# A change to a kernel

A Trainium2 kernel in raw Bass. Each change is traced through the code before it is run; then its result is given, and at the end why.

## The inputs

From the reference program:

~~~python
D_MODEL = 1024
BATCH = 1
SEQ = 512
DEPTH = 2
HEAD_DIM = 64
BLOCK = 128
A_Q_HEADS = 8
A_KV_HEADS = 2
A_WINDOW = 128
B_Q_HEADS = 8
B_KV_HEADS = 2
CMP_LEN = 32
CMP_STRIDE = 16
CMP_HIDDEN = 128
SLC_LEN = 64
N_SLC = 16
N_LOCAL_SLC = 2
B_WINDOW = 512
D_FF = 2816
CONV_WIDTH = 3
ROPE_THETA = 10000.0
EPS = 1e-6
TINY = 1e-30
A_WIDTH = A_Q_HEADS * HEAD_DIM
A_KV_WIDTH = A_KV_HEADS * HEAD_DIM
B_WIDTH = B_Q_HEADS * HEAD_DIM
B_KV_WIDTH = B_KV_HEADS * HEAD_DIM
N_NSA_GATES = 3 * B_Q_HEADS
IN_SIZES = (A_WIDTH, A_KV_WIDTH, A_KV_WIDTH,
            B_WIDTH, B_KV_WIDTH, B_KV_WIDTH, B_KV_WIDTH, B_KV_WIDTH, B_KV_WIDTH, B_KV_WIDTH,
            N_NSA_GATES, D_MODEL, D_MODEL)
IN_COLS = sum(IN_SIZES)
SSM_HEAD_DIM = 64
SSM_HEADS = D_MODEL // SSM_HEAD_DIM
SSM_WIDTH = SSM_HEADS * SSM_HEAD_DIM
SSM_GROUPS = 2
SSM_STATE = 128
SSM_CONV = 7
SSM_CHUNK = 128
ATTN_HEAD_DIM = 64
ATTN_HEADS = D_MODEL // ATTN_HEAD_DIM
ATTN_KV_HEADS = ATTN_HEADS // 4
WINDOW = 128
def setup_inputs(seed=0):
    out = dict(first_inputs(seed))
    for name, value in second_inputs(seed + 1).items():
        if name != "x":
            out[name + "_2"] = value
    return out
def setup_inputs(seed=0):
    import zlib
    import numpy as np
    out = dict(_drawn_inputs(seed))
    spreads = {}
    factors = {'cmp_b1': 3.645,
     'ffn_conv_b': 4.15,
     'conv_b_2': 8.0,
     'd_skip_2': 2.67,
     'attn_sink_2': 8.0,
     'ffn_conv_b_2': 8.0,
     'rel_bias_2': 2.743}
    for name, (base, spread) in spreads.items():
        noise = np.random.default_rng([zlib.crc32(name.encode()), seed]).standard_normal(out[name].shape)
        drawn = base * np.exp(spread * noise) if base else spread * noise
        out[name] = __import__('jax').numpy.asarray(drawn.astype(out[name].dtype))
    for name, factor in factors.items():
        out[name] = (out[name] * factor).astype(out[name].dtype)
    return out
~~~

## The kernel

This version passes the check below. Parts that the changes do not touch are left out, as marked.

~~~python
from contextlib import ExitStack
import concourse.bass as bass
import numpy as np
from concourse import mybir
F32 = mybir.dt.float32
F32R = mybir.dt.float32r
I32 = mybir.dt.int32
ALU = mybir.AluOpType
ACT = mybir.ActivationFunctionType
AX = mybir.AxisListType
P = 128
S = 512
NB = S // P
D = 1024
DT = D // P
HD = 64
# ... lines 17 to 31 left out
N_SLOTS = N_TILES + 1
# ... lines 33 to 42 left out
class Stage:
    def __init__(self, sem, name, known):
        self.sem, self.name, self.known = sem, name, known
        self.count, self.i, self.per, self.layer = 0, 0, 0, 0
    def begin(self, layer):
        self.layer, self.count = layer * self.known.get((self.name, "total"), 1), 0
    def end(self):
        self.known[self.name, "total"] = self.count
    def tick(self):
        self.count += 1
        return self.sem, 1
    def so_far(self):
        return self.sem, self.layer + self.i * self.per + self.count
    def mark(self, key):
        self.known[self.name, key] = (self.count, self.per)
    def at(self, layer, key, i=0):
        count, per = self.known.get((self.name, key), (1, 1))
        return self.sem, layer * self.known.get((self.name, "total"), 1) + i * per + count
def rolled(eng, n, body, stages, peel=0):
    starts = [s.count for s in stages]
    for s, start in zip(stages, starts):
        s.per = s.known.get((s.name, "per", start), 1)
    for i in range(peel):
        for s, start in zip(stages, starts):
            s.count = start
            s.i = i
        body(i)
    with eng.Fori(peel, n) as i:
        for s, start in zip(stages, starts):
            s.count, s.i = start, i
        body(i)
    for s, start in zip(stages, starts):
        per = s.count - start
        s.known[s.name, "per", start] = per
        s.count, s.i, s.per = start + n * per, 0, 0
STAGES = """in1_act in1_pe in1_dve cmp_dve cmp_pe cmp_act att1_pe att1_act att1_dve gate1_act osplit_act
osplit_dve br_dve br_act out1_act up1_act up1_dve down1_act post_dve in2_act in2_pe in2_dve conv_act
conv_dve z_act z_dve tok_pe tok_act att2_pe att2_act att2_dve ssd_pe ssd_act ssd_dve ysplit_act
ysplit_dve out2_dve up2_act up2_dve down2_dve once_dve once_act once_pe""".split()
POST = [0, 1, 2, 3, 4, 5] + list(range(8, 17))
POST2 = [2, 3, 12]
PAR1 = 16 * 5
SSD = [(d, c if d == 0 else NB - 1 - c, g) for d in range(2) for c in range(NB) for g in range(2)]
def first_chunk(d, c):
    return c == (0 if d == 0 else NB - 1)
def last_chunk(d, c):
    return c == (NB - 1 if d == 0 else 0)
# ... lines 90 to 95 left out
def build(nc, a, known):
    with ExitStack() as ctx:
        sems = {n: ctx.enter_context(nc.semaphore(n)) for n in STAGES}
        st = {n: Stage(s, n, known) for n, s in sems.items()}
        def norm_stages(name):
            return {k: Stage(ctx.enter_context(nc.semaphore(f"{name}_{k}")), f"{name}_{k}", known)
                    for k in ("sq", "pe", "rs", "dve", "hi")}
        norm = {n: norm_stages(n) for n in ("pre1", "post1", "fpre1", "fpost1", "pre2", "grp2", "fpre2", "last")}
        sem = {n: ctx.enter_context(nc.semaphore(n)) for n in
               ("raw0", "raw1", "w_split", "tile_used", "consts", "x_in", "par1", "par2", "v_out", "v_in", "y_out", "layer_done",
                "slot_taken", "scores_seen", "swapped")}
# ... lines 107 to 113 left out
        HH = fixed("HH", [P, DT, S], F32R)
        HL = fixed("HL", [P, DT, S], F32R)
# ... lines 116 to 133 left out
        def reg(name, kb, shape, dt=F32, base=None):
            return nc.alloc_sbuf_tensor_at(name, shape, dt, offset=(region if base is None else base) + int(kb * 1024))
# ... lines 136 to 144 left out
        G = reg("G", 36, [P, 16, S])
        W1C = reg("W1C", 36, [P, 2, 16, P])
        NP1 = reg("NP1", 68, [P, 8, S])
# ... lines 148 to 150 left out
        PTS1 = reg("PTS1", 84, [P, 2, S])
# ... lines 152 to 171 left out
        XBC = reg("XBC", 0, [P, 12, S])
        Z = reg("Z", 24, [P, DT, S])
        Q2 = reg("Q2", 40, [P, DT, S])
        K2 = reg("K2", 56, [P, 2, S])
        V2 = reg("V2", 60, [P, NB, 2 * P])
        BIAS = reg("BIAS", 64, [P, 16, 3 * P])
        NP2 = reg("NP2", 88, [P, 8, S])
# ... lines 179 to 186 stand in the diff
        A2 = reg("A2", 76, [P, 2, 8, P])
        MM = reg("MM", 84, [P, 2, 8, P])
        CE = reg("CE", 92, [P, 2, 8, P])
# ... lines 190 to 216 left out
        B = [ctx.enter_context(nc.psum_tensor(f"bank{k}", [P, S], F32)) for k in range(8)]
        def used(ph, l, n):
            return l * N_SLOTS + (ph * DEPTH * N_SLOTS + CREDIT + n + 1)
        def ready(ph, l, n):
            return l * (2 * N_SLOTS) + (ph * DEPTH * N_SLOTS + CREDIT + n + 1) * 2
        def units1():
            out = []
            for i in range(NB):
                for mm in (0, 2):
                    bs = [b for b in (i - 1, i) if b >= 0]
                    mask = BAND[:, (2 - len(bs)) * P:2 * P]
                    out.append(dict(i=i, sink=mm * 2, gate=None, first=mm == 0, last=mm == 2, dst=QA, t0=0, units=[
                        dict(q=QA, t=mm + u // 2, g=u % 2, k=K3[:, 2, :], v=V3[:, 2], vo=0, bs=bs, mask=mask,
                             cmp=None, start=True, stop=True) for u in range(4)]))
            for i in range(NB):
                for m in range(4):
                    bs = list(range(i + 1))
                    mask = CAUS[:, (NB - 1 - i) * P:S]
                    out.append(dict(i=i, sink=None, gate=m * 4, first=m == 0, last=m == 3, dst=QB, t0=0, units=[
                        dict(q=QB, t=m, g=u % 2, k=K3[:, u // 2, :], v=V3[:, u // 2], vo=0, bs=bs, mask=mask,
                             cmp=(u % 2, m) if u < 2 else None, start=u < 2, stop=u >= 2) for u in range(4)]))
            return out
        def units2():
            out = []
            for i in range(NB):
                for tp in range(4):
                    bs = [b for b in (i - 1, i, i + 1) if 0 <= b < NB]
                    j0 = (bs[0] - i + 1) * P
                    us = []
                    for u in range(4):
                        t, g = 2 * tp + u // 2, u % 2
                        kt = t // 4
                        us.append(dict(q=Q2, t=t, g=g, k=K2[:, kt, :], v=V2, vo=kt * P, bs=bs,
                                       mask=BIAS[:, t * 2 + g, j0:j0 + len(bs) * P], cmp=None, start=True, stop=True))
                    out.append(dict(i=i, sink=tp * 4, gate=None, first=tp % 2 == 0, last=tp % 2 == 1, dst=Q2,
                                    t0=4 * (tp // 2), units=us))
# ... lines 253 to 259 stand in the diff
            def scores(b, u):
                un = batches[b]["units"][u]
                i, g = batches[b]["i"], un["g"]
# ... lines 263 to 267 left out
            def turn(b, u):
                un = batches[b]["units"][u]
                pe.wait_ge(*dv.at(l, ("scaled", b, u)))
# ... lines 271 to 278 left out
            def values(b, u):
# ... lines 280 to 289 left out
                for x, kb in enumerate(un["bs"]):
                    last = nc.tensor.matmul(o, un["v"][:, kb, un["vo"] + g * HD:un["vo"] + (g + 1) * HD],
                                            PTS[:, u % 2, x * P:(x + 1) * P],
# ... lines 293 to 298 left out
            prev = None
            for b in range(len(batches)):
                for u in range(4):
# ... lines 302 to 313 stand in the diff
            def exps(b, u):
                w = len(batches[b]["units"][u]["bs"]) * P
                k = (b % 2) * 4 + u
                act.wait_ge(*dv.at(l, ("scored", b, u)))
                nc.scalar.activation(NPb[:, k, :w], NPb[:, k, :w], ACT.Exp, bias=MINS[:, k:k + 1], scale=-1.0,
                                     accum_out=SUMS[:, k:k + 1]).then_inc(*me.tick())
                me.mark(("exp", b, u))
                if u == 3 and batches[b]["sink"] is not None:
                    k = (b % 2) * 4
                    act.wait_ge(*dv.at(l, ("sink", b)))
                    nc.scalar.activation(ES[:, k:k + 4], TS[:, k:k + 4], ACT.Exp).then_inc(*me.tick())
                    me.mark(("sinkexp", b))
            def copy(b, u):
                w = len(batches[b]["units"][u]["bs"]) * P
                act.wait_ge(*pe.at(l, ("t", b, u)))
                if (b, u) > (0, 1):
                    pb, pu = (b, u - 2) if u >= 2 else (b - 1, u + 2)
                    act.wait_ge(*pe.at(l, ("v", pb, pu)))
                nc.scalar.activation(PTS[:, u % 2, :w], B[PTB][:, :w], ACT.Copy).then_inc(*me.tick())
                me.mark(("copied", b, u))
            def outputs(b):
                act.wait_ge(*pe.at(l, ("v", b, 3)))
                bt = batches[b]
                dst = bt["dst"][:, bt["t0"]:bt["t0"] + 4, bt["i"] * P:(bt["i"] + 1) * P]
                nc.scalar.activation(dst, B[OB][:, :].rearrange("p (t q) -> p t q", t=4),
                                     ACT.Copy).then_inc(*me.tick())
                me.mark(("out", b))
            for u in range(4):
                exps(0, u)
            for b in range(nb):
                for u in range(4):
                    copy(b, u)
                    if u == 0 and b and batches[b - 1]["last"]:
# ... lines 347 to 355 stand in the diff
            nb = len(batches)
            def scored(b, u):
                bt = batches[b]
# ... lines 359 to 366 left out
                nc.vector.tensor_tensor_reduce(NPb[:, k, :w], B[SB[u]][:, :w], un["mask"], -SCALE, init, ALU.add,
                                               ALU.min, MINS[:, k:k + 1]).then_inc(*me.tick())
                me.mark(("scored", b, u))
                if u == 3 and bt["sink"] is not None:
                    k = (b % 2) * 4
                    dve.wait_ge(*me.so_far())
# ... lines 373 to 377 left out
            def weights(b):
                bt, k = batches[b], (b % 2) * 4
                r = RR[:, k:k + 4]
                if bt["sink"] is not None:
                    dve.wait_ge(*ac.at(l, ("sinkexp", b)))
                    nc.vector.tensor_tensor(r, SUMS[:, k:k + 4], ES[:, k:k + 4], ALU.add).then_inc(*me.tick())
# ... lines 384 to 386 left out
                dve.wait_ge(*me.so_far())
                nc.vector.reciprocal(r, r).then_inc(*me.tick())
                if bt["gate"] is not None:
                    dve.wait_ge(*me.so_far())
                    nc.vector.tensor_tensor(r, r, GT[:, bt["i"], bt["gate"]:bt["gate"] + 4],
                                            ALU.mult).then_inc(*me.tick())
                dve.wait_ge(*me.so_far())
# ... lines 394 to 401 left out
            for b in range(nb):
# ... lines 403 to 409 left out
                if more:
                    scored(b + 1, 1)
                scaled(b, 3)
# ... lines 413 to 418 stand in the diff
            N = norm[n]
            if not part:
                N["sq"].begin(l)
                N["rs"].begin(l)
            for t, src in enumerate(tiles):
                waits(t)
                if t >= 2:
                    act.wait_ge(*N["pe"].at(l, (part, t - 2)))
                elif part:
                    act.wait_ge(*N["pe"].at(l, (part - 1, len(tiles) - 2 + t)))
                nc.scalar.activation(SQ[:, t % 2, :], src, ACT.Square).then_inc(*N["sq"].tick())
                N["sq"].mark((part, t))
            act.wait_ge(*N["pe"].at(l, (part, len(tiles) - 1)))
            if part:
                act.wait_ge(*N["dve"].at(l, ("ri", part - 1)))
            nc.scalar.activation(RS[:, :], B[NBANK][:, :], ACT.Sqrt, bias=EPSB,
                                 scale=scale).then_inc(*N["rs"].tick())
# ... lines 436 to 439 left out
        def norm_pe(pe, l, n, count, parts=1):
            N = norm[n]
            N["pe"].begin(l)
            for part in range(parts):
                for t in range(count):
                    pe.wait_ge(*N["sq"].at(l, (part, t)))
                    if part and t == 0:
                        pe.wait_ge(*N["rs"].at(l, part - 1))
                    nc.tensor.matmul(B[NBANK][:, :], MEAN, SQ[:, t % 2, :], start=t == 0,
                                     stop=t == count - 1).then_inc(*N["pe"].tick())
                    N["pe"].mark((part, t))
            N["pe"].end()
        def norm_ri(dve, l, n, part=0):
            N = norm[n]
            dve.wait_ge(*N["rs"].at(l, part))
# ... lines 455 to 457 left out
        def split_dve(dve, l, n, tiles, gains, lows, his, part=0):
            N = norm[n]
# ... lines 460 to 473 left out
        def split_act(act, l, n, his, part=0):
            N = norm[n]
# ... lines 476 to 490 left out
                sp.wait_ge(sem["w_split"], ready(ph, l, n - 2))
# ... lines 492 to 506 left out
        def _(pool):
            pool.sem_inc(sem["w_split"], 2 * CREDIT)
            def split(ph, l, n, slot, width, more=0):
                per = [N_SLOTS // 2, N_SLOTS // 2 - 1][slot]
                pool.wait_ge(sem[f"raw{slot}"], l * (16 * per) + loads(ph, per, n, slot))
                pool.wait_ge(sem["tile_used"], used(ph, l, n - 2))
                pool.sem_inc(sem["slot_taken"], 1)
                nc.gpsimd.tensor_scalar(flat(WH, slot)[:, 0:width], RAW[:, slot, 0:width], 1.0, 1.0, ALU.mult,
                                        ALU.mult).then_inc(sem["w_split"], 1)
                pool.wait_ge(sem["w_split"], ready(ph, l, n) - 1)
                nc.gpsimd.tensor_tensor(flat(WL, slot)[:, 0:width], RAW[:, slot, 0:width],
                                        flat(WH, slot)[:, 0:width].bitcast(F32),
                                        ALU.subtract).then_inc(sem["w_split"], 1 + more)
# ... lines 520 to 536 left out
        def _(pe):
            pe.sem_inc(sem["tile_used"], CREDIT)
            def product(out, slot, wk, xh, xl, ks, start, stop):
                n = len(ks)
                for j, k in enumerate(ks):
                    for p, (w, x) in enumerate(((WH, xh), (WH, xl), (WL, xh))):
                        last = nc.tensor.matmul(out, w[:, slot, wk + j, :], x[:, k, :],
                                                start=start and j == 0 and p == 0, stop=stop and j == n - 1 and p == 2)
                return last
# ... lines 546 to 551 stand in the diff
                    pe.wait_ge(*norm[N]["dve"].at(l, ("low", 0, k)))
                    last = product(B[0][:, :], 0 if N.startswith("pre") else T_UP % 2, k, xh, xl, [k], k == 0, k == 7)
                last.then_inc(sem["tile_used"], 1)
            def up(ph, l, N, ac, dv):
                def body(i):
                    for j in range(4):
                        n = i * 4 + (T_UP + j)
                        if isinstance(i, int) and j == 0:
                            first_tile(ph, l, N, HH, HL)
                            continue
                        if not isinstance(i, int):
                            pe.wait_ge(*dv.at(l, ("read", j), i - 1))
                        tile(ph, l, n, (T_UP + j) % 2, j, HH, HL)
                rolled(pe, FT // 2, body, [], peel=1)
            def down_all(ph, l, st_g, st_read):
                pe.wait_ge(*st_g.at(l, ("low", 1), FT // 2 - 1))
                n = DT // 2
                def body(i, first=False, last=False):
                    for m in range(2):
# ... lines 571 to 574 left out
                        pe.wait_ge(sem["w_split"], ready(ph, l, n0 + 1))
                        product(B[m][:, :], 1 - T_DOWN % 2, 0, GH, GL, list(range(KD, FT)), False, True)\
                            .then_inc(sem["tile_used"], 2 if last and m == 1 else 1)
# ... lines 578 to 588 left out
            with pe.Fori(0, DEPTH) as l:
                norm_pe(pe, l, "pre1", DT)
                me, ac, dv = st["in1_pe"], st["in1_act"], st["in1_dve"]
                me.begin(l)
                def post(n):
                    p = POST.index(n)
                    bank = 6 + p % 2
# ... lines 596 to 667 left out
                post(16)
                cmp_turn(3)
                me.end()
# ... lines 671 to 685 stand in the diff
                        n = i * 2 + (T_BR + j)
                        slot = (T_BR + j) % 2
                        if not isinstance(i, int):
                            pe.wait_ge(*st["br_dve"].at(l, ("read", j), i - 1))
                        pe.wait_ge(sem["w_split"], ready(0, l, n))
                        product(B[2 * j][:, :], slot, 0, HH, HL, [0, 1, 2, 3], True, True)
                        product(B[2 * j + 1][:, :], slot, 4, HH, HL, [4, 5, 6, 7], True, True)\
                            .then_inc(sem["tile_used"], 1)
                rolled(pe, 4, branches, [], peel=1)
# ... lines 695 to 707 left out
            with pe.Fori(0, DEPTH) as l:
                norm_pe(pe, l, "pre2", DT)
                me, ac, dv = st["in2_pe"], st["in2_act"], st["in2_dve"]
                me.begin(l)
                def post2(n):
                    p = POST2.index(n)
                    pe.wait_ge(*ac.at(l, ("copied", n)))
                    if p >= 2:
                        pe.wait_ge(*dv.at(l, ("read", POST2[p - 2])))
# ... lines 717 to 721 left out
                for n in range(13):
# ... lines 723 to 727 left out
                    tile(1, l, n, n % 2, n % 2, HH, HL)
# ... lines 729 to 734 left out
                def xbc(i):
                    for j in range(2):
                        if not isinstance(i, int):
# ... lines 738 to 752 stand in the diff
                for x in range(10):
                    if x >= 2:
                        pe.wait_ge(*ac.at(l, x - 2))
                    for b in range(NB):
                        last = nc.tensor.transpose(B[x % 2][:, b * P:(b + 1) * P], XBC[:, x, b * P:(b + 1) * P], ID)
                    last.then_inc(*me.tick())
                    me.mark(x)
                me.end()
                me, ac, dv = st["ssd_pe"], st["ssd_act"], st["ssd_dve"]
                me.begin(l)
                pe.wait_ge(*st["tok_act"].at(l, 9))
                def decays(x):
# ... lines 765 to 767 left out
                    pe.wait_ge(*dv.at(l, ("a2", x)))
# ... lines 769 to 832 left out
                        pe.wait_ge(sem["w_split"], ready(1, l, n + 1))
                        product(B[m][:, :], 1 - T_OUT2 % 2, 0, HH, HL, list(range(8)), False, True)\
                            .then_inc(sem["tile_used"], 1)
# ... lines 836 to 841 left out
        def _(act):
# ... lines 843 to 856 left out
            def up_act(l, ph, conv_both):
                me, dv = st[f"up{ph + 1}_act"], st[f"up{ph + 1}_dve"]
                me.begin(l)
                def body(i):
                    for q in range(2):
                        for j in (2 * q, 2 * q + 1):
                            n = i * 4 + (T_UP + j)
                            act.wait_ge(sem["tile_used"], used(ph, l, n))
# ... lines 865 to 872 left out
                            if conv_both or j % 2 == 0:
                                nc.scalar.activation(CV[:, j, :], B[j][:, :], ACT.Identity, bias=b,
                                                     scale=w).then_inc(*me.tick())
# ... lines 876 to 888 left out
            with act.Fori(0, DEPTH) as l:
# ... lines 890 to 901 left out
                me, pe, dv = st["in1_act"], st["in1_pe"], st["in1_dve"]
# ... lines 903 to 927 left out
                def cmp_exp(i):
                    act.wait_ge(*cdv.at(l, ("less", i)))
                    n = NC_[:, i % 2, :, :]
                    nc.scalar.activation(n, n, ACT.Exp, scale=-1.0).then_inc(*cm.tick())
                    cm.mark(("exp", i))
                def cmp_copy(i):
                    act.wait_ge(*cpe.at(l, ("t", i)))
                    nc.scalar.activation(PCT[:, i, :, :].rearrange("p g q -> p (g q)"), B[4 + i % 2][:, 0:2 * P],
                                         ACT.Copy).then_inc(*cm.tick())
                    cm.mark(("pct", i))
                for n in range(17):
# ... lines 939 to 946 left out
                    act.wait_ge(sem["tile_used"], used(0, l, n))
                    src = B[n % 2][:, :]
                    if n in POST:
                        p = POST.index(n)
                        if p >= 2:
                            act.wait_ge(*pe.at(l, ("post", POST[p - 2])))
                            act.wait_ge(*dv.at(l, ("read", POST[p - 2])))
                    if 9 <= n <= 12:
                        nc.scalar.activation(QR[:, n - 9, :], src, ACT.Copy).then_inc(*me.tick())
                    elif n in (6, 7):
                        nc.scalar.activation(CB[:, n - 6, :], src, ACT.Copy).then_inc(*me.tick())
                    elif n == 8:
                        nc.scalar.activation(STG[:, p % 2, :], src, ACT.Tanh, scale=0.5).then_inc(*me.tick())
                    else:
                        nc.scalar.activation(STG[:, p % 2, :], src, ACT.Copy).then_inc(*me.tick())
                    me.mark(("copied", n))
                    if n == 7:
                        swap()
                cmp_copy(2)
                cmp_exp(3)
# ... lines 967 to 985 stand in the diff
                    me.mark(("hi", t))
                me.end()
                me, dv = st["br_act"], st["br_dve"]
                me.begin(l)
                def mixed(i):
                    for j in range(2):
                        act.wait_ge(*dv.at(l, ("sum", j), i))
                        nc.scalar.activation(MXH[:, i * 2 + j, :], U1[:, j, :], ACT.Copy,
                                             scale=0.5).then_inc(*me.tick())
                        me.mark(("hi", j))
                rolled(act, 4, mixed, [me])
# ... lines 997 to 999 left out
                def out1(i):
                    for j in range(2):
                        act.wait_ge(sem["tile_used"], used(0, l, i * 2 + (T_OUT1 + j)))
                        nc.scalar.activation(Y1[:, i * 2 + j, :], B[j][:, :], ACT.Copy).then_inc(*me.tick())
# ... lines 1004 to 1020 left out
                        act.wait_ge(sem["tile_used"], used(0, l, i * 4 + (T_DOWN + 2 * m + 1)))
# ... lines 1022 to 1029 left out
            with act.Fori(0, DEPTH) as l:
# ... lines 1031 to 1041 left out
                me, pe, dv = st["in2_act"], st["in2_pe"], st["in2_dve"]
# ... lines 1043 to 1046 left out
                for n in range(13):
                    act.wait_ge(sem["tile_used"], used(1, l, n))
# ... lines 1049 to 1053 left out
                    if n < 2:
                        nc.scalar.activation(K2[:, n, :], src, ACT.Copy).then_inc(*me.tick())
                    elif n < 4:
                        nc.scalar.activation(STG2[:, p % 2, :], src, ACT.Copy).then_inc(*me.tick())
                    elif n < 12:
                        nc.scalar.activation(Q2[:, n - 4, :], src, ACT.Copy).then_inc(*me.tick())
# ... lines 1060 to 1063 left out
                act.wait_ge(*dv.at(l, "nabs"))
                nc.scalar.activation(DTMP[:, 1, :], DTMP[:, 1, :], ACT.Exp).then_inc(*me.tick())
                me.mark("e")
                me.end()
                me, dv = st["conv_act"], st["conv_dve"]
                me.begin(l)
                def conv(i):
# ... lines 1071 to 1103 stand in the diff
                    act.wait_ge(*pe.at(l, x))
                    dst = XT[:, :, x * P:(x + 1) * P] if x < 8 else BT[:, :, (x - 8) * P:(x - 7) * P]
                    nc.scalar.activation(dst, B[x % 2][:, :].rearrange("p (b c) -> p b c", b=NB),
                                         ACT.Copy).then_inc(*me.tick())
                    me.mark(x)
                me.end()
                me, pe, dv = st["ssd_act"], st["ssd_pe"], st["ssd_dve"]
                me.begin(l)
                for x, (d, c, g) in enumerate(SSD):
# ... lines 1113 to 1120 left out
                    if keep:
                        act.wait_ge(*pe.at(l, ("dcs", x)))
                        if x >= 2 and x - 2 in KEEPS:
                            act.wait_ge(*dv.at(l, ("dsx", x - 2)))
# ... lines 1125 to 1135 left out
                act.wait_ge(*st["ssd_dve"].at(l, ("y", 15)))
                for t in range(8):
                    nc.scalar.activation(HH[:, t, :], Q2[:, t, :], ACT.Copy).then_inc(*me.tick())
# ... lines 1139 to 1141 left out
                for part in range(2):
                    norm_act(act, l, "grp2", [XBC[:, 4 * part + t, :] for t in range(4)],
                             lambda t, part=part: act.wait_ge(*st["ysplit_dve"].at(l, ("z", 4 * part + t))),
                             scale=2.0, part=part)
# ... lines 1146 to 1161 left out
        def _(dve):
# ... lines 1163 to 1217 left out
                            dve.wait_ge(sem["tile_used"], used(ph, l, i * 4 + (T_UP + 2 * q + 1)))
# ... lines 1219 to 1230 left out
            with dve.Fori(0, DEPTH) as l:
                N = norm["pre1"]
# ... lines 1233 to 1279 left out
                def c_scaled(i):
# ... lines 1281 to 1287 left out
                    dve.wait_ge(*cm.so_far())
                    V.reciprocal(sm, sm).then_inc(*cm.tick())
                    dve.wait_ge(*cm.so_far())
                    V.tensor_tensor(sm, sm, GT[:, i, 16:24], ALU.mult).then_inc(*cm.tick())
                    dve.wait_ge(*cm.so_far())
                    V.tensor_tensor(n, n, sm.unsqueeze(2).broadcast_to([P, 8, 32]), ALU.mult).then_inc(*cm.tick())
                    cm.mark(("scaled", i))
                for n in POST:
# ... lines 1296 to 1303 left out
                    if n == 8:
                        dve.wait_ge(*pe.at(l, ("post", n)))
                        V.tensor_scalar(GT[:, :, :], ps[:, :].rearrange("p (b c) -> p b c", b=NB)[:, :, 0:32],
                                        0.5, 0.5, ALU.mult, ALU.add).then_inc(*me.tick())
# ... lines 1308 to 1312 left out
                    dve.wait_ge(*me.so_far())
# ... lines 1314 to 1316 left out
                    me.mark(("read", n))
                    dve.wait_ge(*me.so_far())
                    V.tensor_tensor(dst, T1[:, p % 2, :], T2[:, p % 2, :], ALU.add).then_inc(*me.tick())
                    if n in (12, 13, 14, 15):
                        c_scored(n - 12)
                        c_scaled(n - 12)
# ... lines 1323 to 1329 stand in the diff
                    src = QA[:, t, :] if t < 4 else QB[:, t - 4, :]
                    dve.wait_ge(*ac.at(l, ("hi", t)))
                    V.tensor_tensor(HL[:, t, :], src, HH[:, t, :].bitcast(F32), ALU.subtract).then_inc(*me.tick())
                    me.mark(("low", t))
                me.end()
# ... lines 1335 to 1341 stand in the diff
                        if not isinstance(i, int):
                            dve.wait_ge(*ac.at(l, ("hi", j), i - 1))
                            dve.wait_ge(*me.so_far())
                        m = i * 2 + j
                        V.scalar_tensor_tensor(U1[:, j, :], G[:, m, :], 1.0, B[2 * j][:, :], ALU.add,
                                               ALU.mult).then_inc(*me.tick())
                        V.scalar_tensor_tensor(U2[:, j, :], G[:, m + 8, :], 1.0, B[2 * j + 1][:, :], ALU.add,
                                               ALU.mult).then_inc(*me.tick())
                        me.mark(("read", j))
                        dve.wait_ge(*me.so_far())
                        V.tensor_tensor(U1[:, j, :], U1[:, j, :], U2[:, j, :], ALU.add).then_inc(*me.tick())
# ... lines 1353 to 1359 left out
                def add_norm(n, Yb, gains):
                    N = norm[n]["dve"]
                    N.begin(l)
                    norm_ri(dve, l, n)
                    for t in range(DT):
                        V.scalar_tensor_tensor(Yb[:, t, :], Yb[:, t, :], gains[t], RI[:, :], ALU.mult,
                                               ALU.mult).then_inc(*N.tick())
                        dve.wait_ge(*N.so_far())
                        V.tensor_tensor(X[:, t, :], X[:, t, :], Yb[:, t, :], ALU.add).then_inc(*N.tick())
# ... lines 1369 to 1380 left out
            with dve.Fori(0, DEPTH) as l:
# ... lines 1382 to 1418 left out
                s(V.tensor_tensor(ADT[:, :, :], DTK[:, :, :], AROW.unsqueeze(1).broadcast_to([P, NB, 32]), ALU.mult))
                me.end()
                me, ac = st["conv_dve"], st["conv_act"]
                me.begin(l)
                dve.wait_ge(*st["in2_dve"].so_far())
                def conv(i):
                    for j in range(2):
# ... lines 1426 to 1428 left out
                        for k in (0, 1, 2, 4, 5, 6):
                            d = 3 - k
                            lo, hi = max(d, 0), S + min(d, 0)
                            V.scalar_tensor_tensor(CC[:, j, lo:hi], src[:, lo - d:hi - d],
                                                   P2[:, c + (XW + 12 * k), :], CC[:, j, lo:hi], ALU.mult,
                                                   ALU.add).then_inc(*me.tick())
# ... lines 1435 to 1459 stand in the diff
                def w():
                    dve.wait_ge(*me.so_far())
                def spread(x):
# ... lines 1463 to 1507 left out
                def results(x):
# ... lines 1509 to 1513 left out
                    if d == 0:
                        for t in range(4):
                            yt = XBC[:, 4 * g + t, ts]
                            V.scalar_tensor_tensor(yt, yt, P2[:, DSK + 4 * g + t, :], B[6][:, t * P:(t + 1) * P],
                                                   ALU.mult, ALU.add).then_inc(*me.tick())
                    else:
                        yt = XBC[:, 4 * g:4 * g + 4, ts]
                        V.tensor_tensor(yt, yt, B[6][:, :].rearrange("p (t l) -> p t l", t=4),
                                        ALU.add).then_inc(*me.tick())
                    me.mark(("y", x))
                    if keep:
# ... lines 1525 to 1528 left out
                        if off:
# ... lines 1530 to 1532 left out
                            V.tensor_tensor(hst, hst, b7, ALU.add).then_inc(*me.tick())
# ... lines 1534 to 1541 left out
                    if x:
                        results(x - 1)
                results(len(SSD) - 1)
                me.end()
# ... lines 1546 to 1553 stand in the diff
                    V.tensor_tensor(HL[:, t, :], Q2[:, t, :], HH[:, t, :].bitcast(F32),
                                    ALU.subtract).then_inc(*me.tick())
                    me.mark(("low", t))
                me.end()
                norm["grp2"]["dve"].begin(l)
                for part in range(2):
                    norm_ri(dve, l, "grp2", part)
                    split_dve(dve, l, "grp2", [XBC[:, 4 * part + t, :] for t in range(4)], gain2(NS)[4 * part:],
                              [YML[:, 4 * part + t, :] for t in range(4)], [YMH[:, 4 * part + t, :] for t in range(4)],
                              part=part)
# ... lines 1564 to 1566 left out
                def out2(i):
                    for m in range(2):
                        dve.wait_ge(sem["tile_used"], used(1, l, i * 4 + (T_OUT2 + 2 * m + 1)))
                        V.tensor_tensor(X[:, i * 2 + m, :], X[:, i * 2 + m, :], B[m][:, :],
                                        ALU.add).then_inc(*me.tick())
# ... lines 1572 to 1582 left out
                def down2(i):
                    for m in range(2):
                        dve.wait_ge(sem["tile_used"], used(1, l, i * 4 + (T_DOWN + 2 * m + 1)))
                        V.tensor_tensor(X[:, i * 2 + m, :], X[:, i * 2 + m, :], B[m][:, :],
                                        ALU.add).then_inc(*me.tick())
# ... lines 1588 to 1592 left out
            N = norm["last"]["dve"]
# ... lines 1594 to 1601 left out
def constants():
# ... lines 1603 to 1624 left out
    half = HD // 2
# ... lines 1626 to 1637 left out
def tiles(w, cols):
# ... lines 1639 to 1648 left out
def lay_out(x):
# ... lines 1650 to 1653 left out
    half = lambda w: w.reshape(w.shape[0] // P, P, w.shape[1] // P, P)
# ... lines 1655 to 1658 left out
    at = np.cumsum([0, 512, 128, 128, 512, 128, 128, 128, 128, 128, 128, 24, 1024, 1024])
    qa, ka, va, qb, kcb, vcb, ksb, vsb, kwb, vwb, gn, ga, gb = (np.arange(at[k], at[k + 1]) for k in range(13))
    gate = [gn[(g * 4 + m) * 3 + 1 + kind] for m in range(4) for kind in range(2) for g in range(2)]
    gate += [gn[(g * 4 + m) * 3] for g in range(2) for m in range(4)]
    for l in range(DEPTH):
        w = x["w_in"][l]
        parts = [tiles(w, np.concatenate([ksb, kwb, ka, vsb, vwb, va, kcb, vcb])), tiles(pad_cols(w[:, gate]), None),
# ... lines 1666 to 1682 left out
        parts = [tiles(w, np.concatenate([k, v, q[pair2]])), tiles(pad_cols(w[:, dt]), None),
# ... lines 1684 to 1699 left out
    ins.update(wide0=np.stack(wide[0]), wide1=np.stack(wide[1]), deep0=np.stack(deep[0]), deep1=np.stack(deep[1]),
               p1=np.stack(p1), p2=np.stack(p2), w1c=np.stack([np.stack(w) for w in w1c]), w2c=np.stack(w2c))
    return {k: np.ascontiguousarray(v) for k, v in ins.items()}
def program(ins, new_bass):
    known = {}
# ... lines 1705 to 1710 left out
        before = dict(known)
# ... lines 1712 to 1722 left out
~~~

## The check

Each version is built for the chip and then run in the instruction-level simulator with its race detector on. The run must end, and the outputs must be finite and agree with the reference within bounds. A version can fail by a data race, a semaphore race, a deadlock, NaN or inf, wrong values, a read of memory that it has not written, or a refusal by the build. The simulator fills memory that was never written with NaN and refuses most reads of bytes that still belong to an earlier tile.

## Change 1, to the kernel above

~~~diff
--- before.py
+++ after.py
@@ -179,8 +179,7 @@
         PTS2 = reg("PTS2", 104, [P, 2, S])
         STG2 = reg("STG2", 108, [P, 2, S])
         CC = reg("CC", 88, [P, 2, S])
-        CT = reg("CT", 92, [P, 2, S])
-        CH = reg("CH", 96, [P, 2, S])
+        ZT = reg("ZT", 108, [P, 2, S])
         DTMP = reg("DTMP", 100, [P, 6, P])
         XT = reg("XT", 56, [P, NB, D])
         BT = reg("BT", 72, [P, NB, 2 * P])
@@ -253,7 +252,12 @@
             return out
         SB = [2, 3, 4, 5]
         PTB, OB = 6, 7
-        def att_pe(pe, l, batches, pfx, NPb, PTS, first_wait):
+        def parts(steps, tiles):
+            n = 4 * tiles
+            at = [(s + 1) * n // steps for s in range(steps)]
+            return {s: at[s] - 1 for s in range(steps) if at[s] > (at[s - 1] if s else 0)}
+        PARTS1, PARTS2 = parts(4 * 24, 16), parts(4 * 16, 8)
+        def att_pe(pe, l, batches, pfx, NPb, PTS, first_wait, between):
             me, ac, dv = st[pfx + "_pe"], st[pfx + "_act"], st[pfx + "_dve"]
             me.begin(l)
             first_wait()
@@ -302,12 +306,13 @@
                     turn(b, u)
                     if b + 1 < len(batches):
                         scores(b + 1, u)
+                    between(b * 4 + u)
                     if prev:
                         values(*prev)
                     prev = (b, u)
             values(*prev)
             me.end()
-        def att_act(act, l, batches, pfx, NPb, PTS):
+        def att_act(act, l, batches, pfx, NPb, PTS, between):
             me, pe, dv = st[pfx + "_act"], st[pfx + "_pe"], st[pfx + "_dve"]
             me.begin(l)
             nb = len(batches)
@@ -347,9 +352,10 @@
                         outputs(b - 1)
                     if b + 1 < nb:
                         exps(b + 1, u)
+                    between(b * 4 + u)
             outputs(nb - 1)
             me.end()
-        def att_dve(dve, l, batches, pfx, NPb, nsink_off, first_wait):
+        def att_dve(dve, l, batches, pfx, NPb, first_wait, between=None):
             me, pe, ac = st[pfx + "_dve"], st[pfx + "_pe"], st[pfx + "_act"]
             me.begin(l)
             first_wait()
@@ -413,6 +419,8 @@
                 if more:
                     scored(b + 1, 2)
                     scored(b + 1, 3)
+                if between:
+                    between(b)
             me.end()
         NBANK = 2
         def norm_act(act, l, n, tiles, waits, scale=1.0, part=0):
@@ -546,6 +554,15 @@
             def tile(ph, l, n, slot, bank, xh, xl, ks=range(8), start=True, stop=True, more=0):
                 pe.wait_ge(sem["w_split"], ready(ph, l, n))
                 product(B[bank][:, :], slot, 0, xh, xl, list(ks), start, stop).then_inc(sem["tile_used"], 1 + more)
+            def quarter(ph, l, part, first, bank, dv, key):
+                n, q = first + part // 4, part % 4
+                if q == 0:
+                    pe.wait_ge(sem["w_split"], ready(ph, l, n))
+                    if part >= 8:
+                        pe.wait_ge(*dv.at(l, (key, part // 4 - 2)))
+                last = product(B[bank(n)][:, :], n % 2, 2 * q, HH, HL, [2 * q, 2 * q + 1], q == 0, q == 3)
+                if q == 3:
+                    last.then_inc(sem["tile_used"], 1)
             def first_tile(ph, l, N, xh, xl):
                 pe.wait_ge(sem["w_split"], ready(ph, l, 0 if N.startswith("pre") else T_UP))
                 for k in range(8):
@@ -671,15 +688,12 @@
                 cm.end()
                 def cmp_done():
                     pe.wait_ge(*st["cmp_act"].at(l, ("pct", NB - 1)))
-                att_pe(pe, l, units1(), "att1", NP1, PTS1, cmp_done)
+                def gates(step):
+                    if step in PARTS1:
+                        quarter(0, l, PARTS1[step], 17, lambda n: (n - 17) % 2, st["gate1_act"], "gate")
                 pe.wait_ge(*st["in1_act"].at(l, ("copied", 16)))
-                def gates(i):
-                    for j in range(2):
-                        if not isinstance(i, int):
-                            pe.wait_ge(*st["gate1_act"].at(l, ("gate", j), i - 1))
-                        tile(0, l, i * 2 + (17 + j), (17 + j) % 2, j, HH, HL)
-                rolled(pe, 8, gates, [], peel=1)
-                pe.wait_ge(*st["gate1_act"].at(l, ("gate", 1), 7))
+                att_pe(pe, l, units1(), "att1", NP1, PTS1, cmp_done, gates)
+                pe.wait_ge(*st["gate1_act"].at(l, ("gate", 15)))
                 pe.wait_ge(*st["osplit_dve"].at(l, ("low", 7)))
                 def branches(i):
                     for j in range(2):
@@ -738,15 +752,14 @@
                             pe.wait_ge(*st["conv_dve"].at(l, ("read", j), i - 1))
                         tile(1, l, i * 2 + (13 + j), (13 + j) % 2, (13 + j) % 2, HH, HL)
                 rolled(pe, 6, xbc, [], peel=1)
-                def zt(i):
+                def zt(step):
+                    if step in PARTS2:
+                        quarter(1, l, PARTS2[step], 25, lambda n: n % 2, st["z_dve"], "z")
+                def conv_read():
                     for j in range(2):
-                        if isinstance(i, int):
-                            pe.wait_ge(*st["conv_dve"].at(l, ("read", j), 5))
-                        else:
-                            pe.wait_ge(*st["z_act"].at(l, ("read", j), i - 1))
-                        tile(1, l, i * 2 + (25 + j), (25 + j) % 2, (25 + j) % 2, HH, HL)
-                rolled(pe, 4, zt, [], peel=1)
-                att_pe(pe, l, units2(), "att2", NP2, PTS2, lambda: pe.wait_ge(*st["z_dve"].at(l, ("z", 1), 3)))
+                        pe.wait_ge(*st["conv_dve"].at(l, ("read", j), 5))
+                    pe.wait_ge(*st["conv_act"].at(l, ("silu", 1), 5))
+                att_pe(pe, l, units2(), "att2", NP2, PTS2, conv_read, zt)
                 me, ac = st["tok_pe"], st["tok_act"]
                 me.begin(l)
                 pe.wait_ge(*st["att2_act"].at(l, ("out", 15)))
@@ -967,19 +980,21 @@
                 cmp_copy(3)
                 me.end()
                 cm.end()
-                att_act(act, l, units1(), "att1", NP1, PTS1)
-                me = st["gate1_act"]
-                me.begin(l)
-                def gates(i):
-                    for j in range(2):
-                        act.wait_ge(sem["tile_used"], used(0, l, i * 2 + (17 + j)))
-                        nc.scalar.activation(G[:, i * 2 + j, :], B[j][:, :], ACT.Tanh, scale=0.5).then_inc(*me.tick())
-                        me.mark(("gate", j))
-                rolled(act, 8, gates, [me])
-                me.end()
+                gt = st["gate1_act"]
+                gt.begin(l)
+                def gates(step):
+                    part = PARTS1.get(step, 0)
+                    if part % 4 == 3:
+                        k = part // 4
+                        act.wait_ge(sem["tile_used"], used(0, l, 17 + k))
+                        nc.scalar.activation(G[:, k, :], B[k % 2][:, :], ACT.Tanh, scale=0.5).then_inc(*gt.tick())
+                        gt.mark(("gate", k))
+                att_act(act, l, units1(), "att1", NP1, PTS1, gates)
+                gt.end()
                 me = st["osplit_act"]
                 me.begin(l)
                 act.wait_ge(sem["tile_used"], used(0, l, N_IN - 1))
+                act.wait_ge(*st["att1_act"].at(l, ("out", 23)))
                 for t in range(8):
                     src = QA[:, t, :] if t < 4 else QB[:, t - 4, :]
                     nc.scalar.activation(HH[:, t, :], src, ACT.Copy).then_inc(*me.tick())
@@ -1071,33 +1086,31 @@
                     for j in range(2):
                         act.wait_ge(sem["tile_used"], used(1, l, i * 2 + (13 + j)))
                         if not isinstance(i, int):
-                            act.wait_ge(*dv.at(l, ("silu", j), i - 1))
+                            act.wait_ge(*me.so_far())
                         c = i * 2 + j
                         nc.scalar.activation(CC[:, j, :], B[(13 + j) % 2][:, :], ACT.Identity,
                                              bias=P2[:, c + XB, :],
                                              scale=P2[:, c + (XW + 3 * 12), :]).then_inc(*me.tick())
                         me.mark(("affine", j))
                         act.wait_ge(*dv.at(l, ("conv", j), i))
-                        nc.scalar.activation(CT[:, j, :], CC[:, j, :], ACT.Tanh, scale=0.5).then_inc(*me.tick())
-                        nc.scalar.activation(CH[:, j, :], CC[:, j, :], ACT.Copy, scale=0.5).then_inc(*me.tick())
-                        me.mark(("half", j))
+                        nc.scalar.activation(XBC[:, c, :], CC[:, j, :], ACT.Silu).then_inc(*me.tick())
+                        me.mark(("silu", j))
                 rolled(act, 6, conv, [me], peel=1)
                 me.end()
-                me, dv = st["z_act"], st["z_dve"]
-                me.begin(l)
-                def zt(i):
-                    for j in range(2):
-                        act.wait_ge(sem["tile_used"], used(1, l, i * 2 + (25 + j)))
-                        if isinstance(i, int):
-                            act.wait_ge(*st["conv_dve"].at(l, ("silu", j), 5))
-                        else:
-                            act.wait_ge(*dv.at(l, ("z", j), i - 1))
-                        nc.scalar.activation(CT[:, j, :], B[(25 + j) % 2][:, :], ACT.Tanh, scale=0.5).then_inc(*me.tick())
-                        nc.scalar.activation(CH[:, j, :], B[(25 + j) % 2][:, :], ACT.Copy, scale=0.5).then_inc(*me.tick())
-                        me.mark(("read", j))
-                rolled(act, 4, zt, [me], peel=1)
-                me.end()
-                att_act(act, l, units2(), "att2", NP2, PTS2)
+                zm = st["z_act"]
+                zm.begin(l)
+                def zt(step):
+                    part = PARTS2.get(step, 0)
+                    if part % 4 == 3:
+                        k = part // 4
+                        act.wait_ge(sem["tile_used"], used(1, l, 25 + k))
+                        if k >= 2:
+                            act.wait_ge(*st["z_dve"].at(l, ("z", k - 2)))
+                        nc.scalar.activation(ZT[:, k % 2, :], B[(25 + k) % 2][:, :], ACT.Tanh,
+                                             scale=0.5).then_inc(*zm.tick())
+                        zm.mark(("tanh", k))
+                att_act(act, l, units2(), "att2", NP2, PTS2, zt)
+                zm.end()
                 me, pe = st["tok_act"], st["tok_pe"]
                 me.begin(l)
                 for x in range(10):
@@ -1323,7 +1336,7 @@
                 me.mark("end")
                 me.end()
                 cm.end()
-                att_dve(dve, l, units1(), "att1", NP1, 0, lambda: dve.wait_ge(*st["cmp_dve"].so_far()))
+                att_dve(dve, l, units1(), "att1", NP1, lambda: dve.wait_ge(*st["cmp_dve"].so_far()))
                 me, ac = st["osplit_dve"], st["osplit_act"]
                 me.begin(l)
                 for t in range(8):
@@ -1335,7 +1348,7 @@
                 me, ac = st["br_dve"], st["br_act"]
                 me.begin(l)
                 dve.wait_ge(*st["osplit_dve"].at(l, ("low", 7)))
-                dve.wait_ge(*st["gate1_act"].at(l, ("gate", 1), 7))
+                dve.wait_ge(*st["gate1_act"].at(l, ("gate", 15)))
                 def mixed(i):
                     for j in range(2):
                         dve.wait_ge(sem["tile_used"], used(0, l, i * 2 + (T_BR + j)))
@@ -1435,25 +1448,25 @@
                             dve.wait_ge(*me.so_far())
                         me.mark(("conv", j))
                         me.mark(("read", j))
-                        dve.wait_ge(*ac.at(l, ("half", j), i))
-                        V.scalar_tensor_tensor(XBC[:, c, :], CT[:, j, :], 1.0, CH[:, j, :], ALU.add,
-                                               ALU.mult).then_inc(*me.tick())
-                        me.mark(("silu", j))
                 rolled(dve, 6, conv, [me], peel=1)
                 me.end()
-                me, ac = st["z_dve"], st["z_act"]
-                me.begin(l)
-                def zt(i):
-                    for j in range(2):
-                        dve.wait_ge(*ac.at(l, ("read", j), i))
-                        V.scalar_tensor_tensor(Z[:, i * 2 + j, :], CT[:, j, :], 1.0, CH[:, j, :], ALU.add,
-                                               ALU.mult).then_inc(*me.tick())
-                        me.mark(("z", j))
-                rolled(dve, 4, zt, [me])
-                me.end()
+                zm = st["z_dve"]
+                zm.begin(l)
+                def zt(b):
+                    for step in range(4 * b - 4, 4 * b):
+                        part = PARTS2.get(step, 0)
+                        if part % 4 == 3:
+                            k = part // 4
+                            dve.wait_ge(*st["z_act"].at(l, ("tanh", k)))
+                            V.scalar_tensor_tensor(Z[:, k, :], ZT[:, k % 2, :], 1.0, B[(25 + k) % 2][:, :], ALU.add,
+                                                   ALU.mult).then_inc(*zm.tick())
+                            zm.mark(("z", k))
                 def att_first():
+                    dve.wait_ge(*st["conv_act"].at(l, ("silu", 1), 5))
                     dve.wait_ge(sem["v_in"], l * 16 + 16)
-                att_dve(dve, l, units2(), "att2", NP2, 0, att_first)
+                att_dve(dve, l, units2(), "att2", NP2, att_first, zt)
+                zt(NB * 4)
+                zm.end()
                 me, pe, ac = st["ssd_dve"], st["ssd_pe"], st["ssd_act"]
                 me.begin(l)
                 dve.wait_ge(*st["tok_act"].at(l, 9))
@@ -1546,8 +1559,10 @@
                 me, ac = st["ysplit_dve"], st["ysplit_act"]
                 me.begin(l)
                 dve.wait_ge(*st["ssd_dve"].so_far())
+                dve.wait_ge(*st["z_dve"].so_far())
                 for t in range(8):
-                    V.tensor_tensor(XBC[:, t, :], XBC[:, t, :], Z[:, t, :], ALU.mult).then_inc(*me.tick())
+                    V.scalar_tensor_tensor(XBC[:, t, :], XBC[:, t, :], 0.5, Z[:, t, :], ALU.mult,
+                                           ALU.mult).then_inc(*me.tick())
                     me.mark(("z", t))
                 for t in range(8):
                     dve.wait_ge(*ac.at(l, ("hi", t)))
~~~

### Trace

1. Hunks in order.
- Regions: CT (92) and CH (96) go; ZT [P,2,S] appears at 108 KiB, the offset of STG2.
- `parts`, PARTS1, PARTS2 and a `between` hook are added to att_pe, att_act and att_dve; `nsink_off` is dropped.
- `quarter` issues a fourth of a weight tile.
- PE: the gate tiles 17..32 move into att1 (banks 0, 1) and the z tiles 25..32 into att2 (banks 1, 0).
- ACT: gates go inside att1, osplit gains a wait on att1 `("out", 23)`, conv ends with Silu into XBC, and z keeps only Tanh into ZT.
- DVE: conv loses its silu multiply, z runs inside att2 as (ZT+1)*bank, and ysplit multiplies by 0.5.

2. Step tables. units1 has 4*2 + 4*4 = 24 batches, so 96 steps; `at[s] = (s+1)*64//96` gives 0,1,2,2,3,4. PARTS1 is {1:0, 2:1, 4:2, 5:3, ...}, and step 95 holds part 63. units2 has 16 batches, so 64 steps; `at[s] = (s+1)*32//64` gives {1:0, 3:1, ..., 63:31}. No step gains two parts, so none is skipped. `get(step, 0)` yields 0, and 0 % 4 is not 3, so idle and negative steps do nothing.

3. Do slots and banks match? Gate tile n=17+k uses slot n%2 and bank (n-17)%2 = k%2; ACT reads `B[k % 2]`. z tile n=25+k uses bank n%2; ACT and DVE read `B[(25 + k) % 2]`. Weight index 2q with k rows 2q, 2q+1 covers all eight. Start falls only at q=0 and j=0, stop at q=3. Attention uses banks 2 to 7, so its start flags leave the open group's zero region alone. One `tile_used` increment per tile keeps the numbering.

4. Bank reuse. Tiles 17 and 18 have no wait in `quarter`, but PE first waits on in1 `("copied", 16)`. Tile 15's copy precedes it on ACT's FIFO, so both banks are drained. Tile 19 is part 8 and waits for gate 0; tile 32 waits for gate 13. For z, `conv_read` waits both reads of trip 5 and silu (1,5), which clears banks 0 and 1. Tile 27 waits z 0. DVE reads the bank only after `("tanh", k)`, so ACT and DVE do not meet in one bank.

5. Can the interleaving lock in att1? At step 5 PE issues scores, then the last quarter of tile 17. ACT at step 5 does its copy and exps, then waits for tile 17. The scored results it needed come from scores issued before that quarter. Tile 19 starts at part 8, step 13-1=12 or later, and needs gate 0 from ACT step 5. Exactly: at[12] = 13*64//96 = 8, at[13] = 9, so part 8 is at step 13. The distance remains eight steps, and the wait points backwards.

6. Can att2 lock? Tile k ends at step 8k+7. DVE's `zt(b)` covers steps 4b-4 to 4b-1, so z k runs at the end of batch 2k+2. That batch needs scores (2k+3,3), issued by PE at step 8k+11. PE asks for z k at step 8k+17. ACT's tanh k needs z k-2, finished at DVE batch 2k-2, while ACT is in batch 2k+1. DVE's wait on tanh k needs only step 8k+7 work. For k=7, step 63 falls to `zt(NB * 4)`, range 60..63. No cycle shows.

7. ZT. Tanh k writes half k%2 after z k-2 has read it. k=0 and 1 have no such wait, and the bytes were STG2, read by PE's transposes, which in2_dve waits for. conv on DVE starts after `st["in2_dve"].so_far()`, and ACT waits on conv results, so the readers are done. ZT spans 108 to 112 KiB; PTS2 ends at 108 and NP2 at 104. Leaving CT's old place was needed, since NP2 (88 to 104) is live with z.

8. Conv. ACT writes affine into CC[j], DVE accumulates, ACT waits `("conv", j)` and writes Silu into XBC[c]. Trip 0 is peeled and each j has its own CC half. In trip 1, j=0, `me.so_far()` is layer + 1*4 + 0, so all four earlier ticks landed, including both silu reads. For j=1 it is 6, also enough. Trip 5 repeats this with 20 and 22. DVE's affine wait lies in lines left out.

9. XBC changes its writer from DVE to ACT. Earlier tenants were ordered before DVE's conv; ACT's write follows a conv semaphore, so that order is inherited. Readers: PE transposes run after `conv_read`; DVE's SSD reads follow `att_first`, which waits silu (1,5). The latter wait also covers CC being overwritten by NP2.

10. Did the removed PE wait on z cover Q2, K2 or V2? K2 and Q2 copies are ACT work before conv, so silu (1,5) implies them. V2 is used in `values`, after a DVE scale that follows `v_in`. Both remain covered.

11. G at 36 to 68 KiB is now written while attention reads. NP1 starts exactly at 68 and PTS1 at 84, so those are disjoint. W1C (36 to 52) was read by PE before tile 17; ACT writes G after tile 17's completion, and the Trainium skill's TensorE page says matmuls complete in program order. The offsets of QA, QB, K3, V3 and PCT are left out; the printed lines show no overlap.

12. HH and HL are read by quarters through the attentions. osplit rewrites HH only after `used(0, l, N_IN - 1)`, and HL after hi. The removed block sat between attention's outputs and osplit; the new `("out", 23)` wait makes the QA/QB read safe, as 24 batches end at 23. In phase 2, ysplit follows SSD, well after tile 32.

13. Branches: PE waits gate 15 and low 7; DVE waits gate 15. The old key `("gate", 1)` is gone from every printed waiter. ysplit waits `st["z_dve"].so_far()`, which is 8 per layer.

14. Values and legality. 2*silu(z) = (tanh(z/2)+1)*z, halved in ysplit: correct. The z instruction takes one SBUF and one PSUM tensor, fp32, allowed. Silu is in the Trainium skill's ScalarE function list; by that page a load is put before every activation that needs one. Whether a hidden line still reads `nsink_off` cannot be seen; both callers passed 0, which suggests an unused name. SP's own waits between tile loads are also left out.

15. Weighing: no printed line yields a fault. The riskiest new access is ACT's G write during att1, closed as far as printed by G ending where NP1 begins and by the `tile_used` wait; next is DVE's NP2 write over CC, closed by the silu (1,5) wait in `att_first`. The remaining risk lies in the hidden offsets and SP waits. The forecast is that the version should pass.

Verdict before the run: it passes the check (chance of passing: 77 in 100).

### Result

The version failed with a data race.

~~~text
PsumBankConflict: PSUM bank conflict (core 0): PE WRITE(bank0) and the earlier DVE READ(bank0) both use PSUM bank 0, partitions 0-31, and nothing orders them: the earlier instruction is DVE instruction #1763 and engine PE is only synchronized with DVE instructions through #1762.
Prior Instruction I-14810 : DVE TensorScalarPtr wait:S[z_act]>=R[DVE_tmp_13656] out=[dt.float32@Z_102_set+3584:[[4096, 128], [1, 512]]] in=[dt.float32@ZT_111_set+512:[[1024, 128], [1, 512]], 1, dt.float32@bank0_set:[[512, 128], [1, 512]]] op0=AluOpType.add reverse0=False op1=AluOpType.mult reverse1=False apply_transpose=False is_tensor_scalar_addr=False is_scalar_tensor_tensor=True is_tensor_tensor_scan=False negate_second_output=False  update:S[z_dve]++1
Current Instruction I-6018 :  PE Matmult wait:S[att2_act]>=R[PE_tmp_6015] out=[dt.float32@bank0_set:[[512, 128], [1, 128]]] in=[dt.float32@CON_55_set:[[1921, 128], [1, 128]], dt.float32@XBC_101_set:[[6144, 128], [1, 128]]] start_tensor_calc=True stop_tensor_calc=True is_transpose=True tile_size=(128, 128) tile_position=(0, 0) 
~~~

## Trying a fix

The earlier instruction, DVE #1763, reads `B[0]` and writes `Z` at 3584 = 7*512 from `ZT` at 512: it is z 7, as (25+7)%2 = 0. The current one is the first PE transpose of `XBC`, into `B[0]`, waiting on `att2_act`.

`zt(b)` covers steps up to 4b-1, so step 63 is left to `zt(NB * 4)`, after `att_dve`. `("out", 15)` follows the last values and hence DVE's last scaling, but not z 7; PE's synchronization ends at #1762. `quarter` asks only for z 5 at tile 32. The change dropped PE's wait on the final z before attention and replaced it nowhere.

PE must wait for `("z", 7)` before the transposes. Bank 1's z 6 precedes batch 15's last scaling. For att1, the wait on gate 15 already exists.

~~~diff
--- before.py
+++ after.py
@@ -764,4 +764,5 @@
                 me.begin(l)
                 pe.wait_ge(*st["att2_act"].at(l, ("out", 15)))
+                pe.wait_ge(*st["z_dve"].at(l, ("z", 7)))
                 for x in range(10):
                     if x >= 2:
~~~

The wait asks for 8 increments per layer, so z 7 has left bank 0 before the transpose. It also puts ACT's later copies after z 7, since they wait for the transposes. No cycle arises: z 7 needs tanh 7 and tile 32, both issued before this wait. The next layer's increments follow it through tile 25. Left-out lines, such as a reader of a removed key, could still hide a second fault. Chance of passing: 86 in 100.

The patched version passed the check.

The run bears out the missing wait, though the patched version was not run on a chip. The patch cures the fault: PE waits for the count of z 7 before bank 0 is written again. It gives up only the overlap of the first transposes with z 7; the interleaved gates and z tiles stay. The printed code shows no other place to mend; for the left-out lines only the passed check speaks.

## Why change 1 failed

The rule is in the Trainium skill's PSUM page: two engines on one bank and quadrant must be ordered. Without order a chip could raise `PSUM_COLLISION` or let the z step read transposed data.

Before the change DVE's z step read only CT and CH; of the z tiles' banks ACT alone was the reader, and PE's waits on `z_act` and on the last z covered its reads.

The trace in hindsight. Step 10 asked only whether the removed PE wait on z had covered "Q2, K2 or V2", and never asked which PE write into banks 0 and 1 must now follow DVE's new read of them. Step 4 checked bank reuse between z tiles and at entry from conv, but stopped at the last z tile. The next user of the banks, `nc.tensor.transpose(B[x % 2]...` in the tok stage, was visited in step 9, as a reader of XBC. Step 4's words "ACT and DVE do not meet in one bank" are false past that tile too: ACT's tok copy of bank 0 waits only for the transposes, which did not wait for z 7.

Step 6 had already written that for k=7 "step 63 falls to `zt(NB * 4)`", which is outside `att_dve`. Set beside the transposes' wait on `("out", 15)`, an ACT semaphore, that was enough to show the gap. Step 15 then said "no printed line yields a fault", which is false. The step arithmetic of steps 2 and 6 holds, and the patched version keeps it.

To carry over. When a change gives a PSUM bank a new reader, or moves a read of it, follow the bank past the last tile to its next use by another engine in the same quadrant. Check that this use is ordered after the final read, by a wait on it or through another engine, especially where that read is issued after the loop.
